# A change to a kernel

A Trainium2 kernel in Tile. Each change is traced through the code before it is run; then its result is given, and at the end why.

## The inputs

From the reference program:

~~~python
D_MODEL = 1024
BATCH = 1
SEQ = 512
DEPTH = 1
DEC_BATCH = 1
DEC_SEQ = 64
PAST_LEN = 512
CHUNK = 64
N_HEADS = 16
KV_HEADS = 4
HEAD_DIM = 64
GROUP = N_HEADS // KV_HEADS
WINDOW = 128
N_WIN_CHUNKS = WINDOW // CHUNK
BAND = WINDOW + CHUNK
CONV_W = 31
D_CONV = D_MODEL
D_FF = ((8 * D_MODEL // 3 + 255) // 256) * 256
NUM_BUCKETS = 32
MAX_DISTANCE = 128
EPS = 1e-6
NEG = -1e30
Q_W = N_HEADS * HEAD_DIM
KV_W = KV_HEADS * HEAD_DIM
IN_W = Q_W + 2 * KV_W + 2 * D_CONV + 2 * D_MODEL
kernel_name = "chunk_causal_hybrid_swa_conformer_step"
_drawn_inputs = setup_inputs
def setup_inputs(seed: int = 0) -> dict:
    key = jax.random.key(seed)
    ks = jax.random.split(key, 32)
    f32 = jnp.float32
    nrm = lambda k, s, sc: jax.random.normal(k, s, f32) * sc
    return {
        "x_prompt": nrm(ks[0], (BATCH, SEQ, D_MODEL), 1.0),
        "x_sample": nrm(ks[1], (DEC_BATCH, DEC_SEQ, D_MODEL), 1.0),
        "cache_k": nrm(ks[2], (DEPTH, DEC_BATCH, WINDOW, KV_HEADS, HEAD_DIM), 1.0),
        "cache_v": nrm(ks[3], (DEPTH, DEC_BATCH, WINDOW, KV_HEADS, HEAD_DIM), 1.0),
        "cache_conv": nrm(ks[4], (DEPTH, DEC_BATCH, CONV_W - 1, D_CONV), 0.5),
        "c_prompt": nrm(ks[5], (BATCH, D_MODEL), 1.0),
        "c_sample": nrm(ks[6], (DEC_BATCH, D_MODEL), 1.0),
        "rel_table": nrm(ks[7], (NUM_BUCKETS, N_HEADS), 0.5),
        "w_ada": nrm(ks[8], (DEPTH, D_MODEL, 6 * D_MODEL), 0.5 * D_MODEL ** -0.5),
        "b_ada": nrm(ks[9], (DEPTH, 6 * D_MODEL), 0.01),
        "norm1_g": 1.0 + nrm(ks[10], (DEPTH, D_MODEL), 0.02),
        "norm2_g": 1.0 + nrm(ks[11], (DEPTH, D_MODEL), 0.02),
        "w_in": nrm(ks[12], (DEPTH, D_MODEL, IN_W), D_MODEL ** -0.5),
        "sink": nrm(ks[13], (DEPTH, N_HEADS), 0.5),
        "w_attn_out": nrm(ks[14], (DEPTH, Q_W, D_MODEL), Q_W ** -0.5),
        "dw_w": nrm(ks[15], (DEPTH, CONV_W, D_CONV), CONV_W ** -0.5),
        "dw_b": nrm(ks[16], (DEPTH, D_CONV), 0.01),
        "conv_ln_g": 1.0 + nrm(ks[17], (DEPTH, D_CONV), 0.02),
        "conv_ln_b": nrm(ks[18], (DEPTH, D_CONV), 0.01),
        "w_conv_out": nrm(ks[19], (DEPTH, D_CONV, D_MODEL), D_CONV ** -0.5),
        "w_out": nrm(ks[20], (DEPTH, D_MODEL, D_MODEL), D_MODEL ** -0.5),
        "w_ffn_up": nrm(ks[21], (DEPTH, D_MODEL, 2 * D_FF), D_MODEL ** -0.5),
        "w_ffn_down": nrm(ks[22], (DEPTH, D_FF, D_MODEL), D_FF ** -0.5),
        "final_g": 1.0 + nrm(ks[23], (D_MODEL,), 0.02),
    }
def setup_inputs(seed=0):
    import zlib
    import numpy as np
    out = dict(_drawn_inputs(seed))
    spreads = {}
    factors = {'rel_table': 5.102,
     'b_ada': 3.868,
     'norm1_g': 2.773,
     'norm2_g': 8.0,
     'sink': 64.0,
     'dw_b': 8.0,
     'conv_ln_g': 23.231,
     'conv_ln_b': 46.683,
     'final_g': 8.078}
    for name, (base, spread) in spreads.items():
        noise = np.random.default_rng([zlib.crc32(name.encode()), seed]).standard_normal(out[name].shape)
        drawn = base * np.exp(spread * noise) if base else spread * noise
        out[name] = __import__('jax').numpy.asarray(drawn.astype(out[name].dtype))
    for name, factor in factors.items():
        out[name] = (out[name] * factor).astype(out[name].dtype)
    return out
~~~

## The kernel

This version passes the check below. Parts that the changes do not touch are left out, as marked.

~~~python
import math
from contextlib import ExitStack, contextmanager
import numpy as np
import concourse.bass as bass
import concourse.tile as tile
from concourse import mybir
from concourse._compat import with_exitstack
from concourse.masks import make_identity
F32 = mybir.dt.float32
BF16 = mybir.dt.bfloat16
F32R = mybir.dt.float32r
AF = mybir.ActivationFunctionType
ALU = mybir.AluOpType
PSUM = bass.MemoryType.PSUM
DRAM = bass.MemoryType.DRAM
P = 128
D = 1024
KT = D // P
NS = 64
NP = 512
NT = NS + NP
CA = 320
CB = NT - CA
HALF = ((0, CA), (CA, NT))
SEG = (((0, NS, 1), (NS, CA, 0)), ((CA, NT, 0),))
NCH = NT // 64
DFF = 2816
FT = DFF // P
CW = 31
HIST = CW - 1
ZW = HIST + NS + HIST + NP
YW = NT + HIST
EPS = 1e-6
WINDOW = 128
BAND = WINDOW + 64
NB_KEYS = WINDOW + NT
NBLK = NB_KEYS // 64
V_N1, V_N2, V_NF, V_LG, V_LB, V_DB, V_BA, V_DW, V_SK, V_CT = 0, 8, 16, 24, 32, 40, 48, 96, 344, 352
V_W = 368
SH1, SC1, GT1, SH2, SC2, GT2 = 0, 8, 16, 24, 32, 40
N_EARLY = 4
SIDE = 5
LOADS = (0, -1, 1, 2, 3, -2, 4, 5, 6, 7)
ROW_SH = (0,)
COL_SH = tuple(k for k in range(KT) if k not in ROW_SH)
ENG = mybir.EngineType
TAPS = [2, 1, 1]
N_GLU = [("g", i) if s == 0 else ("a", i) for i in range(8) for s in range(2)]
N_P0 = [("v", 0), ("k", 0)] + [("q", i) for i in range(4)]
N_P1 = [("v", 1), ("k", 1)] + [("q", 4 + i) for i in range(4)]
N_GA = [("ga", i) for i in range(8)]
N_GB = [("gb", i) for i in range(8)]
N_IN = N_GLU + N_P0 + N_P1 + N_GB[:N_EARLY] + N_GA + N_GB[N_EARLY:]
@with_exitstack
def layer_kernel(ctx: ExitStack, tc: tile.TileContext, a):
    nc = tc.nc
    cp = ctx.enter_context(tc.tile_pool(name="cp", bufs=1))
    ps = ctx.enter_context(tc.tile_pool(name="ps", bufs=1, space=PSUM))
    dr = ctx.enter_context(tc.tile_pool(name="dr", bufs=1, space=DRAM))
    def sb(shape, tag, dt=F32, bufs=1):
        return cp.tile(shape, dt, tag=tag, name=tag, bufs=bufs)
    def bank(tag):
        return ps.tile([P, 512], F32, tag=tag, name=tag)
    def bank2(tag):
        return ps.tile([P, 2, 512], F32, tag=tag, name=tag)
    vec = sb([P, V_W], "vec")
    nc.sync.dma_start(out=vec, in_=a["vec"])
    one = sb([P, P], "one")
    nc.vector.memset(one, 1.0)
    crow = []
    for g in range(2):
        t = sb([P, D], f"kv{2 + g}")
        (nc.vector if g else nc.gpsimd).memset(t, 0.0)
        nc.sync.dma_start(out=t[0:1], in_=a["crow"][:, D * g : D * g + D])
        crow.append(t)
    ident = sb([P, P], "ident")
    make_identity(nc, ident)
# ... lines 78 to 86 left out
    nc.vector.memset(epsc, EPS)
    def rstd_rows(out, sqs, n, mk, whole=True):
        c = {CA: 80, CB: 128}[n]
        m = n // c
        st = out[:c, 504 : 504 + m]
        rs = sb([P, 4], "rs", bufs=2)[:c, :m]
        dgs = []
        def zero():
            nc.tensor.matmul(st, lhsT=one1[:, :c], rhs=zc[0:1].to_broadcast([1, m]), start=True, stop=False)
        def add(sq, last):
            for j in range(m):
                nc.tensor.matmul(
                    st[:, j : j + 1], lhsT=sq[:, j * c : j * c + c], rhs=ones[:, 0:1], start=False, stop=last and j == m - 1
                )
        def root():
            nc.scalar.activation(out=rs, in_=st, func=AF.Sqrt, bias=epsc[:c])
            nc.vector.reciprocal(out=rs, in_=rs)
            dg = mk()[:c, :n].rearrange("p (j x) -> p j x", x=c)
            dgs.append(dg)
            for j in range(m):
                if j % 2:
                    nc.scalar.activation(out=dg[:, j], in_=ident[:c, :c], func=AF.Copy, scale=rs[:, j : j + 1])
                else:
                    nc.vector.tensor_scalar(out=dg[:, j], in0=ident[:c, :c], scalar1=rs[:, j : j + 1], scalar2=None, op0=ALU.mult)
        def spread():
            for j in range(m):
                nc.tensor.matmul(out[:, j * c : j * c + c], lhsT=one[:c], rhs=dgs[0][:, j], start=True, stop=True)
            return out[:, :n]
        zero()
        if not whole:
            return add, root, spread
        for i, sq in enumerate(sqs):
            add(sq, i == len(sqs) - 1)
        root()
        return spread()
    def shift_split(x, o, hi, lo, f, h):
        for s0, s1, g in SEG[h]:
            xs = x[:, s0 - o : s1 - o]
            nc.scalar.activation(out=hi[:, s0:s1], in_=xs, func=AF.Identity, bias=ada[:, f, g : g + 1])
            nc.vector.scalar_tensor_tensor(
                out=lo[:, s0:s1], in0=xs, scalar=ada[:, f, g : g + 1], in1=hi[:, s0:s1].bitcast(F32),
                op0=ALU.add, op1=ALU.subtract,
            )
    def vcol(o, i):
        return vec[:, o + i : o + i + 1]
    ada = sb([P, 48, 2], "ada")
# ... lines 133 to 141 left out
    DCH = ((0, 8), (8, 16), (16, 22))
# ... lines 143 to 145 left out
    units = []
    for i, (key, _, nk) in enumerate(chunks):
        for k0 in range(0, nk, 4):
# ... lines 149 to 153 left out
    RAW, SPL = 3, 4
    hold = {}
    def load_raw():
        i = state["raw"]
        key, src, nk = chunks[i]
        t = sb([P, KT, P], "wraw", bufs=RAW)
        nc.sync.dma_start(out=t[:, :nk], in_=src)
        raws[i] = t
        state["raw"] = i + 1
    def split_unit():
        i, key, k0, n = units[state["unit"]]
# ... lines 165 to 173 left out
        nc.scalar.copy(out=hi, in_=src)
        nc.gpsimd.tensor_sub(out=lo, in0=src, in1=hi.bitcast(F32))
        split[key, k0] = (hi, lo)
        state["unit"] += 1
    def weights(key, ahead=2):
        while state["unit"] <= min(len(units) - 1, last_unit[key] + ahead):
            split_unit()
        while state["raw"] < min(len(chunks), units[last_unit[key]][0] + 1 + RAW):
            load_raw()
        def w(k, whole=False):
            hi, lo = split[key, k // 4 * 4]
            return hi.rearrange("p k n -> p (k n)") if whole else (hi[:, k % 4], lo[:, k % 4])
        return w
    def mm3(out, w, k, xh, xl, first, last):
        hi, lo = w(k)
        nc.tensor.matmul(out, lhsT=hi, rhs=xh, start=first, stop=False)
        nc.tensor.matmul(out, lhsT=hi, rhs=xl, start=False, stop=False)
        nc.tensor.matmul(out, lhsT=lo, rhs=xh, start=False, stop=last)
    mmtags = {"l": ["m0", "m1"], "i": 0}
    def mmbank():
        l = mmtags["l"]
        mmtags["i"] += 1
        return bank(l[mmtags["i"] % len(l)])
    def gemm(key, xs, halves=(0, 1)):
        out = []
        for h in halves:
            w = weights(key, 1 + h)
            b = mmbank()
            n = HALF[h][1] - HALF[h][0]
            for k in range(KT):
                xh, xl = xs(k, h)
                mm3(b[:, :n], w, k, xh, xl, k == 0, k == KT - 1)
            out.append(b[:, :n])
        return out
    with tc.tile_pool(name="sp", bufs=1) as sp:
        def st(shape, tag, dt=F32, bufs=1):
            return sp.tile(shape, dt, tag=tag, name=tag, bufs=bufs)
        wat = {}
        def load_wat(k):
# ... lines 213 to 223 left out
            wat[k] = t
        def load_first(k0):
            for i in range(SIDE):
                nc.sync.dma_start(out=raws[i][:, k0 : k0 + 4], in_=a["w_in"][i][:, k0 : k0 + 4])
        def in_pair(tags):
            return tuple(sb([P, 4, P], t, F32R) for t in tags)
        def in_kv(j):
            t = sb([P, 2, 4, P], f"kv{j}", F32R)
            return t[:, 0], t[:, 1]
# ... lines 233 to 251 left out
        FULL = ((0, NS, 1), (NS, NT, 0))
        cdram = dr.tile([2, D], F32, tag="cdram", name="cdram")
# ... lines 254 to 260 left out
        ssum = sb([P, NT], "gbr0")
        rstd = sb([P, NT], "gbr2")
        def ada_cols(out, wt, cbt, dumps, gs=(0, 1)):
            for g in gs:
                nc.vector.scalar_tensor_tensor(
                    out=dumps[g], in0=wt, scalar=1.0, in1=cbt[:, g], op0=ALU.mult, op1=ALU.mult,
                    accum_out=out[:, g : g + 1],
                )
        def scales(which, src, bias, norm, k0, k1):
            for k in range(k0, k1):
                nc.vector.scalar_tensor_tensor(
                    out=sc_a[:, which, k], in0=src[:, k], scalar=bias[:, k : k + 1],
                    in1=vcol(norm, k).to_broadcast([P, 2]), op0=ALU.add, op1=ALU.mult,
                )
        def ada_col(k, i0, i1):
            if k in ROW_SH:
                return
            for i in range(i0, i1):
                nc.tensor.matmul(
                    cols[:, 2 * k : 2 * k + 2], lhsT=wat[k][1][:, i], rhs=ct[:, i], start=i == 0, stop=i == KT - 1
                )
        def make_t(k):
            for s0, s1, g in FULL:
                nc.vector.scalar_tensor_tensor(
                    out=xt[k][:, s0:s1], in0=xt[k][:, s0:s1], scalar=sc_a[:, 0, k, g : g + 1],
                    in1=rstd[:, s0:s1], op0=ALU.mult, op1=ALU.mult,
                )
        def shift(k):
            f = SH1 + k
            src = cols[:, 2 * k : 2 * k + 2]
            if k in ROW_SH:
                src = ada[:, f]
                ada_cols(src, wat[k][1], cb, dumps)
            nc.vector.tensor_scalar_add(out=ada[:, f], in0=src, scalar1=vcol(V_BA, f))
        def make_h(k):
            f = SH1 + k
            make_t(k)
            for s0, s1, g in FULL:
                nc.scalar.activation(
                    out=hh[k][:, s0:s1], in_=xt[k][:, s0:s1], func=AF.Identity, bias=ada[:, f, g : g + 1]
                )
            for s0, s1, g in FULL:
                nc.vector.scalar_tensor_tensor(
                    out=hl[k][:, s0:s1], in0=xt[k][:, s0:s1], scalar=ada[:, f, g : g + 1],
                    in1=hh[k][:, s0:s1].bitcast(F32), op0=ALU.add, op1=ALU.subtract,
                )
# ... lines 307 to 319 left out
        with tc.manual_schedule(engines={ENG.PE, ENG.DVE, ENG.Activation, ENG.Pool}):
            nc.scalar.activation(out=ct, in_=vec[:, V_CT : V_CT + 16].rearrange("p (k g) -> p k g", g=2), func=AF.Silu)
            nc.vector.tensor_scalar_add(out=bsc, in0=vec[:, V_BA + SC1 : V_BA + SC1 + 8], scalar1=1.0)
            def broadcast(g):
                t = bank2("cva" if g else "sa")
                for j in range(2):
                    nc.tensor.matmul(
                        t[:, j], lhsT=one, rhs=crow[g][:, 512 * j : 512 * j + 512], start=True, stop=True
                    )
                nc.scalar.activation(out=cb[:, g], in_=t.rearrange("p a b -> p (a b)"), func=AF.Silu)
# ... lines 330 to 350 left out
            def keep_up(n):
                for _ in range(n):
                    nc.tensor.matmul(idle, lhsT=zr.to_broadcast([P, P]), rhs=zr.to_broadcast([P, 512]), start=True, stop=True)
            keep_up(6)
            parts_ = [rstd_rows(outs[h], None, c1 - c0, lambda h=h: sb([P, CA], f"gbr{1 - h}" if h else "lsum"), False) for h, (c0, c1) in enumerate(HALF)]
# ... lines 356 to 379 left out
            for k in range(KT):
# ... lines 381 to 389 left out
                for _ in range({1: 3, 2: 2}.get(k, 0)):
                    split_unit()
        nc.sync.dma_start(out=cdram.rearrange("g d -> (g d)").unsqueeze(0), in_=cb[0:1].rearrange("p g d -> p (g d)"))
    def hx(k, h):
        c0, c1 = HALF[h]
        return hh[k][:, c0:c1], hl[k][:, c0:c1]
    zt = [sb([P, ZW], f"z{i}") for i in range(8)]
    cc = sb([P, 8, HIST], "gbr1")
    nc.sync.dma_start(out=cc, in_=a["ccT"])
    for i in range(8):
        nc.gpsimd.tensor_copy(out=zt[i][:, 0:HIST], in_=cc[:, i])
        nc.gpsimd.memset(zt[i][:, HIST + NS : 2 * HIST + NS], 0.0)
    ncv = sb([P, 8, 2, HIST], "ncv")
    mid = ctx.enter_context(ExitStack())
    ap_ = mid.enter_context(tc.tile_pool(name="ap", bufs=1))
    def at(shape, tag, dt=F32, bufs=1):
        return ap_.tile(shape, dt, tag=tag, name=tag, bufs=bufs)
    Z_P = 2 * HIST + NS
    sgs = {}
    def evac_g(h, b):
        c0, c1 = HALF[h]
        if h == 0:
            sgs[0] = at([P, NT], "sv")
        nc.scalar.activation(out=sgs[0][:, c0:c1], in_=b, func=AF.Sigmoid)
    def evac_a(i, h, b):
        z, s = zt[i], sgs[0]
        if h == 0:
            nc.vector.tensor_mul(out=z[:, HIST : HIST + NS], in0=b[:, :NS], in1=s[:, :NS])
            nc.vector.tensor_mul(out=z[:, Z_P : Z_P + CA - NS], in0=b[:, NS:CA], in1=s[:, NS:CA])
            nc.gpsimd.tensor_copy(out=ncv[:, i, 1], in_=z[:, NS : NS + HIST])
        else:
            nc.vector.tensor_mul(out=z[:, Z_P + CA - NS : ZW], in0=b, in1=s[:, CA:NT])
            nc.gpsimd.tensor_copy(out=ncv[:, i, 0], in_=z[:, ZW - HIST : ZW])
            if i:
                pending.append(i)
    pending, active = [], []
    cvtags = {"l": ["cva", "sa"]}
    def run_bg(n):
        for _ in range(n):
            while pending and len(active) < len(cvtags["l"]):
                used = [c[2] for c in active]
                tag = [t for t in cvtags["l"] if t not in used]
                if not tag:
                    break
                active.append([pending.pop(0), 0, tag[0]])
            if not active:
                return
            c = active.pop(0)
            conv_tap(*c)
            c[1] += 1
            if c[1] < CW:
                active.append(c)
    cvt = {}
    done = []
    def conv_done(i, acc):
        nc.scalar.copy(out=zt[i][:, 0:NS], in_=acc[:, 0:NS])
        nc.scalar.copy(out=zt[i][:, NS:NT], in_=acc[:, NS + HIST : YW])
        done.append(i)
        if len(done) == 2:
            ln["sum"] = sb([P, NT], "lsum")
            nc.gpsimd.tensor_add(out=ln["sum"], in0=zt[done[0]][:, :NT], in1=zt[i][:, :NT])
        elif len(done) > 2:
            nc.gpsimd.tensor_add(out=ln["sum"], in0=ln["sum"], in1=zt[i][:, :NT])
    ln = {}
    def conv_tap(i, j, tag):
        if j == 0:
            cvt[i] = bank2(tag)
        acc = cvt[i].rearrange("p a b -> p (a b)")[:, :YW]
        src = zt[i][:, j : j + YW]
        w = vcol(V_DW, i * CW + j)
        if j == 0:
            nc.vector.tensor_scalar(out=acc, in0=src, scalar1=w, scalar2=vcol(V_DB, i), op0=ALU.mult, op1=ALU.add)
        else:
            nc.vector.scalar_tensor_tensor(out=acc, in0=src, scalar=w, in1=acc, op0=ALU.mult, op1=ALU.add)
        if j == CW - 1:
            conv_done(i, acc)
    pbg = []
    def run_pbg(n):
        for _ in range(min(n, len(pbg))):
            pbg.pop(0)()
    def pool_tap(i, j):
        src = zt[i][:, j : j + YW]
        w = vcol(V_DW, i * CW + j)
        if j == 0:
            cvt[i] = sb([P, YW], "gbr0")
            nc.scalar.activation(out=cvt[i], in_=src, func=AF.Identity, scale=w, bias=vcol(V_DB, i))
            return
        t = at([P, YW], ("ph", "pl")[j % 2])
        nc.scalar.activation(out=t, in_=src, func=AF.Copy, scale=w)
        nc.gpsimd.tensor_add(out=cvt[i], in0=cvt[i], in1=t)
        if j == CW - 1:
            conv_done(i, cvt[i])
    tab = at([32, 16], "tab")
    nc.sync.dma_start(out=tab, in_=a["rel_table"])
    oneh = at([32, 256], "bias0", bufs=2)
    nc.sync.dma_start(out=oneh, in_=a["onehot"])
    rb = bank("s2")
    nc.tensor.matmul(rb[0:16, 0:256], lhsT=tab, rhs=oneh, start=True, stop=True)
    rbs = at([16, 255], "bias1", bufs=2)
    nc.scalar.mul(rbs, rb[0:16, 0:255], -1.0)
    rbd = dr.tile([16, 64 * 255], F32, tag="rbd", name="rbd")
    nc.sync.dma_start(
        out=rbd.rearrange("h (q r) -> h q r", r=255),
        in_=rbs.unsqueeze(1).to_broadcast([16, 64, 255]),
    )
    pbg.extend([(lambda t=t: pool_tap(0, t)) for t in range(CW)])
    for t in range(SIDE):
        for h in range(2):
            if accs[t][h] is None:
                continue
            if t % 2:
                evac_a(t // 2, h, accs[t][h])
            else:
                evac_g(h, accs[t][h])
    def proj(kind, i, halves=(0, 1)):
        for h in halves:
            b = gemm(("in", N_IN.index((kind, i))), hx, (h,))[0]
            if kind == "g":
                evac_g(h, b)
            elif kind == "a":
                evac_a(i, h, b)
            elif kind == "k":
                evac_k(i, h, b)
            elif kind == "v":
                evac_v(i, h, b)
            elif kind == "q":
                evac_q(i, h, b)
            else:
                j = i // 2 if kind == "ga" else gbs(i)
                if h == 0 and i % 2 == 0 and (kind == "ga" or i >= N_EARLY):
                    sigs[j] = sb([P, 2, NT], f"kv{j}")
                c0, c1 = HALF[h]
                o = sigs[j][:, i % 2, c0:c1] if j in sigs else None
                if kind == "gb" and i < N_EARLY:
                    if h == 0:
                        gbr[i] = sb([P, YW], f"gbr{i}") if i < 3 else at([P, NT], "sv")
                    nc.scalar.copy(out=gbr[i][:, c0:c1], in_=b)
                elif kind == "ga":
                    nc.scalar.copy(out=o, in_=b)
                else:
                    nc.scalar.activation(out=o, in_=b, func=AF.Sigmoid)
    sigs, gbr = {}, {}
    def gbs(i):
        return 4 + (i // 2 + 2) % 4
    mmtags["l"] = ["m0", "m1", "s2", "s3"]
    proj(*N_GLU[SIDE - 1], (1,))
    for t in N_GLU[SIDE:]:
        proj(*t)
        run_bg(7)
        run_pbg(3)
    ko = sb([P, 2, 192], "ko")
    vo = sb([P, 2, 192], "vo")
    ckv = sb([P, 2, 2, P], "ckv")
    nc.sync.dma_start(out=ckv, in_=a["ckv"])
    nc.sync.dma_start(out=a["o_cache"], in_=a["ckv_tail"])
    qh = [sb([P, NCH, 4, 64], f"qa{p}", F32R) for p in range(2)]
    ql = [sb([P, NCH, 4, 64], f"qa{2 + p}", F32R) for p in range(2)]
    kh, kl, vh, vl = ([None, None] for _ in range(4))
    nsink = at([P, 8], "nsink")
    nc.vector.tensor_scalar_mul(nsink, vec[:, V_SK : V_SK + 8], -1.0)
    def load_bias(p):
        out = []
        for u in range(2):
            t = at([P, 2, BAND], f"bias{u}", bufs=2)
            for i in range(2):
                for s in range(2):
                    hd = (2 * p + s) * 4 + 2 * u + i
                    src = rbd[hd, 63 : 63 + 254 * 64].rearrange("(q r) -> q r", r=254)[:, :BAND]
                    nc.sync.dma_start(out=t[64 * i : 64 * i + 64, s], in_=src)
            out.append(t)
        return out
    def kv_store(p):
        kh[p] = sb([P, 2, NB_KEYS], f"kv{4 * p}", F32R)
        kl[p] = sb([P, 2, NB_KEYS], f"kv{4 * p + 1}", F32R)
        vh[p] = sb([P, NBLK, P], f"kv{4 * p + 2}", F32R)
        vl[p] = sb([P, NBLK, P], f"kv{4 * p + 3}", F32R)
        for t in (kh[p], kl[p]):
            nc.gpsimd.memset(t[0:64, 1].bitcast(F32), 0.0)
            nc.gpsimd.memset(t[64:128, 0].bitcast(F32), 0.0)
        for t in (vh[p], vl[p]):
            nc.gpsimd.memset(t[0:64, :, 64:128].bitcast(F32), 0.0)
            nc.gpsimd.memset(t[64:128, :, 0:64].bitcast(F32), 0.0)
        put_k(p, ckv[:, 0, p], 0)
        put_v(p, ckv[:, 1, p].rearrange("p (j d) -> p j d", d=64), 0, 2, compact=True)
    def put_k(p, src, c0):
        n = src.shape[-1]
        for s in range(2):
            r = slice(64 * s, 64 * s + 64)
            dst = kh[p][r, s, c0 : c0 + n]
            nc.scalar.copy(out=dst, in_=src[r])
            nc.vector.tensor_sub(out=kl[p][r, s, c0 : c0 + n], in0=src[r], in1=dst.bitcast(F32))
    def put_v(p, src, b0, n, compact=False):
        for s in range(2):
            r = slice(64 * s, 64 * s + 64)
            x = src[r] if compact else src[r, :, 64 * s : 64 * s + 64]
            dst = vh[p][r, b0 : b0 + n, 64 * s : 64 * s + 64]
            nc.scalar.copy(out=dst, in_=x)
            nc.vector.tensor_sub(out=vl[p][r, b0 : b0 + n, 64 * s : 64 * s + 64], in0=x, in1=dst.bitcast(F32))
    def evac_kv_out(t, p, h, b):
        if h == 0:
            nc.scalar.copy(out=t[:, p, 0:64], in_=b[:, 0:64])
        else:
            nc.scalar.copy(out=t[:, p, 64:192], in_=b[:, CB - 128 : CB])
    def evac_k(p, h, b):
        put_k(p, b, WINDOW + HALF[h][0])
        evac_kv_out(ko, p, h, b)
    vds = {}
    def evac_v(p, h, b):
        if h == 0:
            vds[0] = at([P, NCH, 2, 64], "sv")
        vd = vds[0]
        c0, c1 = HALF[h][0] // 64, HALF[h][1] // 64
        nc.scalar.copy(
            out=vd[:, c0:c1],
            in_=b.rearrange("p (c t) -> p c t", t=64).unsqueeze(2).to_broadcast([P, c1 - c0, 2, 64]),
        )
        evac_kv_out(vo, p, h, b)
        for c in range(c0, c1, 4):
            late.append(lambda c=c, n=min(4, c1 - c): turn_v(p, vd, c, n))
    late = []
    def turn_v(p, vd, c, n):
        t = bank("s3")
        for x in range(n):
            nc.tensor.transpose(t[:, x * P : (x + 1) * P], vd[:, c + x].rearrange("p a b -> p (a b)"), ident)
        put_v(p, t[:, : n * P].rearrange("p (c x) -> p c x", x=P), 2 + c, n)
    def evac_q(j, h, b):
        p, i = j // 4, j % 4
        c0, c1 = HALF[h]
        src = b.rearrange("p (c t) -> p c t", t=64)
        dh = qh[p][:, c0 // 64 : c1 // 64, i]
        nc.scalar.activation(out=dh, in_=src, func=AF.Copy, scale=-0.125)
        nc.vector.scalar_tensor_tensor(
            out=ql[p][:, c0 // 64 : c1 // 64, i], in0=src, scalar=-0.125, in1=dh.bitcast(F32),
            op0=ALU.mult, op1=ALU.subtract,
        )
    def chunk_range(ch):
        b0 = 0 if ch == 0 else max(3, ch)
        j0 = 0 if ch <= 0 else max(0, 3 - ch)
        return b0, j0
    biases, sps, probs, pts = {}, {}, {}, {}
    def scores(p, ch, u):
        b0, j0 = chunk_range(ch)
        n = (3 - j0) * 64
        o = j0 * 64
        s = bank("s2")
        sv = s[:, : 2 * n].rearrange("p (s k) -> p s k", s=2)
        k0 = b0 * 64
        lh = qh[p][:, ch, 2 * u : 2 * u + 2].rearrange("p a b -> p (a b)")
        ll = ql[p][:, ch, 2 * u : 2 * u + 2].rearrange("p a b -> p (a b)")
        nc.tensor.matmul(sv, lhsT=lh, rhs=kh[p][:, :, k0 : k0 + n], start=True, stop=False)
        nc.tensor.matmul(sv, lhsT=ll, rhs=kh[p][:, :, k0 : k0 + n], start=False, stop=False)
        nc.tensor.matmul(sv, lhsT=lh, rhs=kl[p][:, :, k0 : k0 + n], start=False, stop=True)
        nm = at([P, 2], "nm", bufs=4)
        den = at([P, 2], "den", bufs=4)
        e = at([P, 2, BAND + 1], f"e{u}")
        nc.vector.tensor_copy(out=e[:, :, BAND], in_=nsink[:, 4 * p + 2 * u : 4 * p + 2 * u + 2])
        for x in range(2):
            c = 4 * p + 2 * u + x
            nc.vector.tensor_tensor_reduce(
                out=e[:, x, o:BAND], in0=sv[:, x], in1=biases[p][u][:, x, o:BAND], scale=1.0,
                scalar=nsink[:, c : c + 1], op0=ALU.add, op1=ALU.min, accum_out=nm[:, x : x + 1],
            )
            nc.scalar.activation(
                out=e[:, x, o:], in_=e[:, x, o:], func=AF.Exp, scale=-1.0,
                bias=nm[:, x : x + 1], accum_out=den[:, x : x + 1],
            )
        probs[u] = (e, den)
    def normalise(p, ch, u):
        _, j0 = chunk_range(ch)
        e, den = probs[u]
        pn = at([P, 3, 2, 64], "pn", bufs=2)
        nc.vector.reciprocal(out=den, in_=den)
        for x in range(2):
            nc.gpsimd.tensor_scalar(
                out=pn[:, j0:3, x], in0=e[:, x, j0 * 64 : BAND].rearrange("p (j t) -> p j t", t=64),
                scalar1=den[:, x : x + 1], scalar2=0.0, op0=ALU.mult, op1=ALU.add,
            )
        probs[u] = pn
    def transposes(p, ch, u):
        _, j0 = chunk_range(ch)
        if u == 0:
            pts[0] = bank2("sa").rearrange("p a b -> p (a b)")[:, : 3 * 256].rearrange("p (j u x) -> p j u x", u=2, x=P)
        for j in range(j0, 3):
            nc.tensor.transpose(pts[0][:, j, u], probs[u][:, j].rearrange("p a b -> p (a b)"), ident)
    def parts(ch):
        _, j0 = chunk_range(ch)
        pt = pts[0]
        ph = at([P, 3, 2, P], "ph", F32R)
        pl = at([P, 3, 2, P], "pl", F32R)
        nc.scalar.copy(out=ph[:, j0:3], in_=pt[:, j0:3])
        nc.vector.tensor_sub(out=pl[:, j0:3], in0=pt[:, j0:3], in1=ph[:, j0:3].bitcast(F32))
        return ph, pl
    def values(p, ch, ph, pl):
        b0, j0 = chunk_range(ch)
        o = bank("s3")[:, :256]
        for j in range(j0, 3):
            blk = b0 + j - j0
            hi = ph[:, j].rearrange("p u x -> p (u x)")
            lo = pl[:, j].rearrange("p u x -> p (u x)")
            nc.tensor.matmul(o, lhsT=vh[p][:, blk], rhs=hi, start=j == j0, stop=False)
            nc.tensor.matmul(o, lhsT=vh[p][:, blk], rhs=lo, start=False, stop=False)
            nc.tensor.matmul(o, lhsT=vl[p][:, blk], rhs=hi, start=False, stop=j == 2)
        src = o.rearrange("p (i t) -> p i t", t=64)
        nc.scalar.copy(out=qh[p][:, ch], in_=src)
        nc.vector.tensor_sub(out=ql[p][:, ch], in0=src, in1=qh[p][:, ch].bitcast(F32))
    kv_store(0)
    kv_store(1)
    mmtags["l"] = ["m0", "m1", "s2"]
    for t in N_P0:
        proj(*t)
        if late and t[0] != "v":
            late.pop(0)()
        run_bg(6)
        run_pbg(2)
    mmtags["l"] = ["m0", "m1"]
    cvtags["l"] = ["cva"]
    while any(c[2] == "sa" for c in active):
        run_bg(1)
    run_pbg(len(pbg))
    fill = [(kind, i, (h,)) for kind, i in N_P1 + N_GB[:N_EARLY] + N_GA for h in range(2)]
    for p in range(2):
        biases[p] = load_bias(p)
    steps = [(p, ch, u) for p in range(2) for ch in range(NCH) for u in range(2)]
    rest = [j for j, st_ in enumerate(steps) if st_[2]]
    free = len(steps) - len(fill)
    gaps = [rest[(2 * j + 1) * len(rest) // (2 * free)] for j in range(free)]
    pv = {}
    with tc.manual_schedule(engines={ENG.PE, ENG.DVE, ENG.Activation, ENG.Pool}):
        for j, (p, ch, u) in enumerate(steps):
            last = steps[j - 1] if j else None
            job = fill.pop(0) if j not in gaps else None
            if job:
                weights(("in", N_IN.index(job[:2])), 1 + job[2][0])
            scores(p, ch, u)
            run_bg(TAPS[0])
            normalise(p, ch, u)
            if job:
                proj(*job)
            run_bg(TAPS[1 + u])
            if late and j > 1 and u == 0:
                late.pop(0)()
            if last:
                transposes(*last)
                if last[2]:
                    pv[0] = last[:2] + parts(last[1])
            if u == 1 and j > 1:
                values(*pv.pop(0))
        proj("gb", N_EARLY, (0,))
        transposes(*steps[-1])
        pv[0] = steps[-1][:2] + parts(steps[-1][1])
        proj("gb", N_EARLY, (1,))
        values(*pv.pop(0))
    for i in range(N_EARLY):
        j = gbs(i)
        if i % 2 == 0:
            sigs[j] = sb([P, 2, NT], f"kv{j}")
        nc.scalar.activation(out=sigs[j][:, i % 2], in_=gbr[i][:, :NT], func=AF.Sigmoid)
    nc.sync.dma_start(out=a["o_k"], in_=ko)
    nc.sync.dma_start(out=a["o_v"], in_=vo)
    nc.sync.dma_start(out=a["o_conv"], in_=ncv)
    run_pbg(len(pbg))
    mid.close()
    with tc.tile_pool(name="lp", bufs=1) as lp:
        def lt(shape, tag, dt=F32, bufs=1):
            return lp.tile(shape, dt, tag=tag, name=tag, bufs=bufs)
        cb2 = lt([P, 2, D], "cb2")
        nc.sync.dma_start(out=cb2.rearrange("p g d -> p (g d)"),
                            in_=cdram.rearrange("g d -> (g d)").partition_broadcast(P))
        dump2 = lt([P, D], "dump2", BF16)
        ada_todo = []
        for j, f in enumerate([GT1 + k for k in range(8)] + [SH2 + k for k in range(8)] + [SC2 + k for k in range(8)] + [GT2 + k for k in range(8)]):
            ada_todo.append((KT + len(ROW_SH) + j, f))
        def ada_bg():
            j, f = ada_todo.pop(0)
            t = lt([P, D], "wat2", bufs=2)
            nc.sync.dma_start(out=t, in_=a["w_ada_n"][j])
            ada_cols(ada[:, f], t, cb2, [dump2, dump2])
            nc.vector.tensor_scalar_add(out=ada[:, f], in0=ada[:, f], scalar1=vcol(V_BA, f))
        mmtags["l"] = ["m0", "m1", "s2", "s3"]
        def ln_mean():
            mu = bank2("sa")
            for h, (c0, c1) in enumerate(HALF):
                nc.tensor.matmul(mu[:, h, : c1 - c0], lhsT=ones, rhs=ln["sum"][:, c0:c1], start=True, stop=True)
            ln["mu"] = mu
        def ln_center(i):
            for h, (c0, c1) in enumerate(HALF):
                nc.vector.tensor_sub(out=zt[i][:, c0:c1], in0=zt[i][:, c0:c1], in1=ln["mu"][:, h, : c1 - c0])
            q = lt([P, NT], "ltmp", bufs=2) if 0 < i < 7 else sb([P, NT], "lsum" if i == 0 else "gbr0")
            nc.scalar.activation(out=q, in_=zt[i][:, :NT], func=AF.Square)
            if i % 7 == 0:
                ln.setdefault("sq", []).append(q)
            else:
                nc.gpsimd.tensor_add(out=ln["sq"][0], in0=ln["sq"][0], in1=q)
        def ln_rstd():
            var = bank2("cva")
            ln["r"] = [
                rstd_rows(var[:, h], [t[:, c0:c1] for t in ln["sq"]], c1 - c0, lambda: lt([P, NT], "ltmp", bufs=2))
                for h, (c0, c1) in enumerate(HALF)
            ]
        ch_, cl_ = [None] * 8, [None] * 8
        def ln_out(i):
            ch_[i], cl_[i] = sb([P, NT], f"h{i}", F32R), sb([P, NT], f"h{8 + i}", F32R)
            z = zt[i][:, :NT]
            for h, (c0, c1) in enumerate(HALF):
                nc.vector.tensor_mul(out=z[:, c0:c1], in0=z[:, c0:c1], in1=ln["r"][h])
            g = lt([P, NT], "ltmp", bufs=2)
            nc.scalar.activation(out=g, in_=z, func=AF.Sigmoid, scale=vcol(V_LG, i), bias=vcol(V_LB, i))
            nc.vector.tensor_scalar(out=z, in0=z, scalar1=vcol(V_LG, i), scalar2=vcol(V_LB, i), op0=ALU.mult, op1=ALU.add)
            nc.vector.tensor_mul(out=g, in0=g, in1=z)
            nc.scalar.copy(out=ch_[i], in_=g)
            nc.vector.tensor_sub(out=cl_[i], in0=g, in1=ch_[i].bitcast(F32))
        def att(k, h):
            p, i = k // 4, k % 4
            c0, c1 = HALF[h]
            return qh[p][:, c0 // 64 : c1 // 64, i], ql[p][:, c0 // 64 : c1 // 64, i]
        while pending or active:
            run_bg(1)
        ln_mean()
        for n in range(N_EARLY + 1, 8):
            proj("gb", n)
        for n in range(8):
            ln_center(n)
        ln_rstd()
        for n in range(8):
            b = gemm(("ao", n), att)
            g = sigs[n // 2][:, n % 2]
            nc.scalar.activation(out=g, in_=g, func=AF.Sigmoid)
            for h, (c0, c1) in enumerate(HALF):
                nc.vector.tensor_mul(out=g[:, c0:c1], in0=b[h], in1=g[:, c0:c1])
            ln_out(n)
        for _ in range(8):
            ada_bg()
        def cx(k, h):
            c0, c1 = HALF[h]
            return ch_[k][:, c0:c1], cl_[k][:, c0:c1]
        mq = [sb([P, 4, NT], f"qa{i}", F32R) for i in range(4)]
        mh = [mq[k // 4][:, k % 4] for k in range(8)]
        ml = [mq[2 + k // 4][:, k % 4] for k in range(8)]
        def in_kv(j, part):
            if part == 0:
                kvw[j] = [sb([P, 2, 4, P], f"kv{2 * j + x}", F32R) for x in range(2)]
            return kvw[j][0][:, part], kvw[j][1][:, part]
        kvw = {}
        for j in range(4):
            for part in range(2):
                hold[("wo", 2 + j), 4 * part] = lambda j=j, part=part: in_kv(j, part)
        for n in range(8):
            b = gemm(("co", n), cx)
            ya = sigs[n // 2][:, n % 2]
            g = sigs[gbs(n)][:, n % 2]
            for h, (c0, c1) in enumerate(HALF):
                nc.vector.tensor_mul(out=g[:, c0:c1], in0=b[h], in1=g[:, c0:c1])
                m = lt([P, CA], "ltmp", bufs=2)
                nc.vector.tensor_add(out=m[:, : c1 - c0], in0=ya[:, c0:c1], in1=g[:, c0:c1])
                nc.scalar.copy(out=mh[n][:, c0:c1], in_=m[:, : c1 - c0])
                nc.vector.tensor_sub(out=ml[n][:, c0:c1], in0=m[:, : c1 - c0], in1=mh[n][:, c0:c1].bitcast(F32))
            for _ in range(3):
                ada_bg()
        scales(1, ada[:, SC2 : SC2 + 8], one[:, 0:8], V_N2, 0, 8)
    fp = ctx.enter_context(tc.tile_pool(name="fp", bufs=1))
    def ft(shape, tag, dt=F32, bufs=1):
        if tag.startswith("gbr"):
            return sb(shape, tag, dt)
        return fp.tile(shape, dt, tag=tag, name=tag, bufs=bufs)
# ... lines 854 to 858 left out
    x1 = []
# ... lines 860 to 863 left out
    def mx(k, h):
        c0, c1 = HALF[h]
        return mh[k][:, c0:c1], ml[k][:, c0:c1]
    def residual(n, h, b, kind, ssq, base=None):
        c0, c1 = HALF[h]
        for s0, s1, g in SEG[h]:
            nc.vector.scalar_tensor_tensor(
                out=x1[n][:, s0:s1], in0=b[:, s0 - c0 : s1 - c0], scalar=ada[:, kind + n, g : g + 1],
                in1=x1[n][:, s0:s1], op0=ALU.mult, op1=ALU.add,
            )
        q = sb([P, CA], ("ko", "vo")[h]) if n == 0 else ft([P, CA], "sq", bufs=3)
        nc.scalar.activation(out=q[:, : c1 - c0], in_=x1[n][:, c0:c1], func=AF.Square)
        if n % 7 == 0:
            ssq.append(q)
        else:
            nc.gpsimd.tensor_add(out=ssq[0][:, : c1 - c0], in0=ssq[0][:, : c1 - c0], in1=q[:, : c1 - c0])
    def half_rstd(h, ssq, tag):
        n = HALF[h][1] - HALF[h][0]
        return rstd_rows(bank(tag), [t[:, :n] for t in ssq], n, lambda: sb([P, CA], "lsum"))
    h2 = [sb([P, NT], f"h{i}", F32R) for i in range(16)]
    def make_h2(k, h, r):
        c0, c1 = HALF[h]
        x = ft([P, CA], "xh", bufs=2)
        for s0, s1, g in SEG[h]:
            nc.vector.scalar_tensor_tensor(
                out=x[:, s0 - c0 : s1 - c0], in0=x1[k][:, s0:s1], scalar=sc_a[:, 1, k, g : g + 1],
                in1=r[:, s0 - c0 : s1 - c0], op0=ALU.mult, op1=ALU.mult,
            )
        shift_split(x, c0, h2[k], h2[8 + k], SH2 + k, h)
# ... lines 893 to 902 left out
    def h2x(k, h):
        c0, c1 = HALF[h]
        return h2[k][:, c0:c1], h2[8 + k][:, c0:c1]
    fparts = []
    kvf = {}
    def halves(t):
        return [t[:, :CA], t[:, CA:NT]]
    for i in range(FT):
        if i < 8:
            if i % 4 == 0:
                fq = [sb([P, 4, NT], f"qa{i // 4 + 2 * x}", F32R) for x in range(2)]
            fparts.append([halves(fq[x][:, i % 4]) for x in range(2)])
        elif i < 16:
            j = i - 8
            if j % 2 == 0:
                for x in range(2):
                    kvf[j + x] = sb([P, 2 * NT + CB], f"kv{j + x}", F32R)
            fparts.append([halves(kvf[j - j % 2 + x][:, (j % 2) * NT :]) for x in range(2)])
        elif i < 20:
            t = ft([P, 2, CA], f"fx{i}", F32R)
            fparts.append([[t[:, x], kvf[2 * (i - 16) + x][:, 2 * NT :]] for x in range(2)])
        else:
            fparts.append([halves(ft([P, NT], t, F32R)) for t in xtags[2 * i - 36 : 2 * i - 34]])
    for i in range(FT):
        sil = []
        for h, b in enumerate(gemm(("fg", i), h2x)):
            n = HALF[h][1] - HALF[h][0]
            s = ft([P, CA], "tmp", bufs=3)[:, :n]
            nc.scalar.activation(out=s, in_=b, func=AF.Silu)
            sil.append(s)
        for h, b in enumerate(gemm(("fu", i), h2x)):
            s = sil[h]
            nc.vector.tensor_mul(out=s, in0=b, in1=s)
            nc.scalar.copy(out=fparts[i][0][h], in_=s)
            nc.vector.tensor_sub(out=fparts[i][1][h], in0=s, in1=fparts[i][0][h].bitcast(F32))
    ssqs = [[], []]
    rf = [None, None]
    def finals(h):
        c0, c1 = HALF[h]
        r = half_rstd(h, ssqs[h], "sa" if h else "cva")
        for k in range(8):
            nc.vector.scalar_tensor_tensor(
                out=x1[k][:, c0:c1], in0=x1[k][:, c0:c1], scalar=vcol(V_NF, k), in1=r, op0=ALU.mult, op1=ALU.mult,
            )
            nc.sync.dma_start(out=a["o_y"][:, k, c0:c1], in_=x1[k][:, c0:c1])
    for n in range(8):
        ws = [weights(("fd", n, j)) for j in range(3)]
        for h, (c0, c1) in enumerate(HALF):
            b = mmbank()[:, : c1 - c0]
            for k in range(FT):
                j = k // 8
                mm3(b, ws[j], k - 8 * j, fparts[k][0][h], fparts[k][1][h], k == 0, k == FT - 1)
            residual(n, h, b, GT2, ssqs[h])
            if n == 7:
                finals(h)
def rel_buckets():
    rel = np.arange(256, dtype=np.int64) - (WINDOW + 63)
    nb, max_exact = 16, 8
    n = np.abs(rel)
    nf = np.maximum(n, 1).astype(np.float32)
    large = max_exact + (
        np.log(nf / np.float32(max_exact)) / np.float32(math.log(128 / max_exact)) * np.float32(nb - max_exact)
    ).astype(np.int32)
    large = np.minimum(large, nb - 1)
    return np.where(rel > 0, nb, 0) + np.where(n < max_exact, n, large)
def kernel(**inputs):
    import concourse.bacc as bacc
    from concourse.bass_utils import run_bass_kernel_spmd
    x = {k: np.asarray(v) for k, v in inputs.items()}
    cat = np.concatenate
    cont = np.ascontiguousarray
    def tiles(w):
        k, n = w.shape
        return cont(w.reshape(k // P, P, n // P, P).transpose(2, 1, 0, 3))
    def cols(v):
        return v.reshape(-1, P).T
# ... lines 979 to 984 left out
    order = []
    for kind, i in N_IN:
        order.append(qcols[P * i : P * i + P] if kind == "q" else start[kind] + P * i + np.arange(P))
    w_in_t = tiles(w_in[:, cat(order)])
    w_up = x["w_ffn_up"][0]
    up_order = cat([o + P * i + np.arange(P) for i in range(FT) for o in (0, DFF)])
    w_ada = x["w_ada"][0]
    w_ada_k = tiles(cat([w_ada[:, P * (f + k) : P * (f + k + 1)] for k in COL_SH for f in (SH1,)], axis=1))
# ... lines 993 to 1032 left out
    for k, v in arrays.items():
        aps[k] = nc.dram_tensor(k, v.shape, mybir.dt.from_np(v.dtype), kind="ExternalInput").ap()
    for k, s in outs.items():
        aps[k] = nc.dram_tensor(k, s, F32, kind="ExternalOutput").ap()
# ... lines 1037 to 1041 left out
    tail = np.asarray(r["o_cache"])
    def kv(o, old):
        t = np.asarray(o).transpose(2, 1, 0).reshape(192, 4, 64)
        new_s = cat([old.reshape(64, 4, 64), t[:64]], axis=0)
        return cont(t[64:])[None, None], new_s[None, None]
# ... lines 1047 to 1053 left out
~~~

## The check

Each version is built for the chip and then run in the instruction-level simulator with its race detector on. The run must end, and the outputs must be finite and agree with the reference within bounds. A version can fail by a data race, a semaphore race, a deadlock, NaN or inf, wrong values, a read of memory that it has not written, or a refusal by the build. The simulator fills memory that was never written with NaN and refuses most reads of bytes that still belong to an earlier tile. Tile gives a tile its slot at its first write; tiles of one tag take their slots in the order in which the code first writes them, while other ready work may be reordered; a deadlock over slots is found when the kernel is built.

## Change 1, to the kernel above

~~~diff
--- before.py
+++ after.py
@@ -424,8 +424,8 @@
                 pending.append(i)
     pending, active = [], []
     cvtags = {"l": ["cva", "sa"]}
-    def run_bg(n):
-        for _ in range(n):
+    def run_bg(n, first=None):
+        for x in range(n):
             while pending and len(active) < len(cvtags["l"]):
                 used = [c[2] for c in active]
                 tag = [t for t in cvtags["l"] if t not in used]
@@ -434,6 +434,8 @@
                 active.append([pending.pop(0), 0, tag[0]])
             if not active:
                 return
+            if first and x % 3 < 2:
+                active.sort(key=lambda c: c[2] != first)
             c = active.pop(0)
             conv_tap(*c)
             c[1] += 1
@@ -695,14 +697,14 @@
     kv_store(0)
     kv_store(1)
     mmtags["l"] = ["m0", "m1", "s2"]
+    cvtags["l"] = ["cva"]
     for t in N_P0:
         proj(*t)
         if late and t[0] != "v":
             late.pop(0)()
-        run_bg(6)
+        run_bg(6, "sa")
         run_pbg(2)
     mmtags["l"] = ["m0", "m1"]
-    cvtags["l"] = ["cva"]
     while any(c[2] == "sa" for c in active):
         run_bg(1)
     run_pbg(len(pbg))
@@ -739,11 +741,14 @@
         pv[0] = steps[-1][:2] + parts(steps[-1][1])
         proj("gb", N_EARLY, (1,))
         values(*pv.pop(0))
-    for i in range(N_EARLY):
-        j = gbs(i)
-        if i % 2 == 0:
-            sigs[j] = sb([P, 2, NT], f"kv{j}")
-        nc.scalar.activation(out=sigs[j][:, i % 2], in_=gbr[i][:, :NT], func=AF.Sigmoid)
+        for i in range(N_EARLY):
+            j = gbs(i)
+            if i % 2 == 0:
+                sigs[j] = sb([P, 2, NT], f"kv{j}")
+            nc.scalar.activation(out=sigs[j][:, i % 2], in_=gbr[i][:, :NT], func=AF.Sigmoid)
+        for i in range(8):
+            g = sigs[i // 2][:, i % 2]
+            nc.scalar.activation(out=g, in_=g, func=AF.Sigmoid)
     nc.sync.dma_start(out=a["o_k"], in_=ko)
     nc.sync.dma_start(out=a["o_v"], in_=vo)
     nc.sync.dma_start(out=a["o_conv"], in_=ncv)
@@ -813,7 +818,6 @@
         for n in range(8):
             b = gemm(("ao", n), att)
             g = sigs[n // 2][:, n % 2]
-            nc.scalar.activation(out=g, in_=g, func=AF.Sigmoid)
             for h, (c0, c1) in enumerate(HALF):
                 nc.vector.tensor_mul(out=g[:, c0:c1], in0=b[h], in1=g[:, c0:c1])
             ln_out(n)
@@ -935,26 +939,65 @@
             nc.vector.tensor_mul(out=s, in0=b, in1=s)
             nc.scalar.copy(out=fparts[i][0][h], in_=s)
             nc.vector.tensor_sub(out=fparts[i][1][h], in0=s, in1=fparts[i][0][h].bitcast(F32))
+    def in_h(j):
+        return tuple(sb([P, 4, P], f"h{2 * j + x}", F32R) for x in range(2))
+    dn = [(u[1], u[2], u[3]) for u in units if u[1][0] == "fd" and u[1][1] > 0]
+    for j, (key, k0, n) in enumerate(dn):
+        hold[key, k0] = lambda j=j % 8, n=n: tuple(t[:, :n] for t in in_h(j))
     ssqs = [[], []]
-    rf = [None, None]
-    def finals(h):
-        c0, c1 = HALF[h]
-        r = half_rstd(h, ssqs[h], "sa" if h else "cva")
+    def down(n, h, ws, k0=0, k1=FT):
+        for k in range(k0, k1):
+            j = k // 8
+            c0, c1 = HALF[h]
+            mm3(accs[h][:, : c1 - c0], ws[j], k - 8 * j, fparts[k][0][h], fparts[k][1][h], k == 0, k == FT - 1)
+    for n in range(7):
+        ws = [weights(("fd", n, j)) for j in range(3)]
+        accs = [mmbank(), mmbank()]
+        for h, (c0, c1) in enumerate(HALF):
+            down(n, h, ws)
+            residual(n, h, accs[h][:, : c1 - c0], GT2, ssqs[h])
+    ws = [weights(("fd", 7, j)) for j in range(3)]
+    accs = [mmbank(), mmbank()]
+    rst = [rstd_rows(bank(("cva", "sa")[h]), None, c1 - c0, lambda: ft([P, CA], "xh", bufs=2), False)
+           for h, (c0, c1) in enumerate(HALF)]
+    def stats(h, i):
+        n = HALF[h][1] - HALF[h][0]
+        rst[h][0](ssqs[h][i][:, :n], i == 1)
+    with tc.manual_schedule(engines={ENG.PE, ENG.DVE, ENG.Activation, ENG.Pool}):
+        nc.scalar.activation(out=sb([P, 4], "rs", bufs=2)[:, 0:1], in_=ssqs[0][0][:, 0:1], func=AF.Sqrt)
+        down(7, 0, ws)
+        residual(7, 0, accs[0][:, :CA], GT2, ssqs[0])
+        stats(0, 0)
+        down(7, 1, ws, 0, 4)
+        stats(0, 1)
+        rst[0][1]()
+        stats(1, 0)
+        down(7, 1, ws, 4, 9)
+        r = rst[0][2]()
         for k in range(8):
             nc.vector.scalar_tensor_tensor(
-                out=x1[k][:, c0:c1], in0=x1[k][:, c0:c1], scalar=vcol(V_NF, k), in1=r, op0=ALU.mult, op1=ALU.mult,
+                out=x1[k][:, :CA], in0=x1[k][:, :CA], scalar=vcol(V_NF, k), in1=r, op0=ALU.mult, op1=ALU.mult,
             )
-            nc.sync.dma_start(out=a["o_y"][:, k, c0:c1], in_=x1[k][:, c0:c1])
-    for n in range(8):
-        ws = [weights(("fd", n, j)) for j in range(3)]
-        for h, (c0, c1) in enumerate(HALF):
-            b = mmbank()[:, : c1 - c0]
-            for k in range(FT):
-                j = k // 8
-                mm3(b, ws[j], k - 8 * j, fparts[k][0][h], fparts[k][1][h], k == 0, k == FT - 1)
-            residual(n, h, b, GT2, ssqs[h])
-            if n == 7:
-                finals(h)
+            nc.sync.dma_start(out=a["o_y"][:, k, :CA], in_=x1[k][:, :CA])
+        for k in range(5, 7):
+            nc.scalar.activation(out=x1[k][:, CA:], in_=x1[k][:, CA:], func=AF.Copy, scale=vcol(V_NF, k))
+        down(7, 1, ws, 9, FT)
+        residual(7, 1, accs[1][:, :CB], GT2, ssqs[1])
+        stats(1, 1)
+        rst[1][1]()
+        r = rst[1][2]()
+        y = sb([P, 8, CB], "qa1")
+        for k in (0, 1, 2, 3, 4, 7):
+            nc.vector.scalar_tensor_tensor(
+                out=y[:, k], in0=x1[k][:, CA:], scalar=vcol(V_NF, k), in1=r, op0=ALU.mult, op1=ALU.mult,
+            )
+            if k == 0:
+                rc = ft([P, CA], "xh", bufs=2)[:, :CB]
+                nc.scalar.copy(out=rc, in_=r)
+                for k in range(5, 7):
+                    nc.gpsimd.tensor_mul(out=y[:, k], in0=x1[k][:, CA:], in1=rc)
+            for k0, k1 in {0: [(0, 1)], 2: [(1, 3), (5, 7)], 4: [(3, 5)], 7: [(7, 8)]}.get(k, []):
+                nc.sync.dma_start(out=a["o_y"][:, k0:k1, CA:], in_=y[:, k0:k1])
 def rel_buckets():
     rel = np.arange(256, dtype=np.int64) - (WINDOW + 63)
     nb, max_exact = 16, 8
~~~

### Trace

1. The diff in order.
 - `run_bg` gains `first`, and sorts `active` on two trips of three.
 - `cvtags["l"] = ["cva"]` moves ahead of the `N_P0` loop, which calls `run_bg(6, "sa")`. Banks `cva` and `sa`.
 - The `gbr` sigmoids move into the manual block. The eight `sigs[i // 2]` sigmoids join them and leave the `ao` loop. Tags `kv0..3`, `kv6`, `kv7`, `gbr0..2`, `sv`.
 - `in_h`, `dn` and `hold` place split weights of `fd` n>0 in tags `h0..h15`.
 - `finals` and its loop become `down`, a loop over n<7 and a manual block for n=7. Tags `rs`, `xh`, `cva`, `sa`, `qa1`; output `o_y`.

2. Can conv bank `sa` still be busy when `transposes` takes it? The GLU loop runs 11 trips of 7 taps, 77 in all. Channels 1 and 2 use 62 and the last 15 give channel 3 (`cva`) 8 and channel 4 (`sa`) 7. In `N_P0`, 6 × 6 = 36 taps run. Trips with x%3 equal to 0 and 1 take `sa`, giving 24, so channel 4 reaches 31 exactly. Channel 3 gets 12 and stands at 20. While two are active, `len(active) < 1` is false and nothing new starts. The retained `while any(c[2] == "sa" ...)` finds none. Left are 11 + 93 = 104 taps against 36 × 3 = 108 in the steps. Each channel's taps stay in order, and `conv_done` accepts channel 4 before 3.

3. Do the moved sigmoids have their data? `fill` holds 18 × 2 = 36 jobs for 36 steps, so `free` is 0 and all of `N_GA` is projected before the block's tail. `proj` writes `sigs[0..3]` by `nc.scalar.copy(out=o, in_=b)`. `gbs(0)` is 6 and `gbs(2)` is 7, so the new tiles take `kv6` and `kv7`, the old `vh[1]` and `vl[1]`. Their last readers are the matmuls of `values(*pv.pop(0))`, written just above. The `sv` tile behind `gbr[3]` is read before `mid.close()`. The second sigmoid left the `ao` loop, so it is applied once. Gates are right.

4. Can the `h` slots be overwritten or wait for ever? `DCH` gives chunks of 8, 8 and 6 row tiles, so 6 units per n; `dn` has 42. Before group n, `weights(("fd", n, 2))` goes two units further, so for n=1 indices 0..7 are split: eight pairs on tags `h0..h15`. For n=2 the indices reach 13; index 8 reuses pair 0, read by group 1, whose matmuls are already written. At n=7, indices 36..41 use pairs 4,5,6,7,0,1, earlier held by 28..33 of groups 5 and 6. None is waiting on a later reader. The tile is 512 words in a slot of at least 576. The last unit has n=2 and is cut by `t[:, :n]`. How `split_unit` consults `hold` is left out; the existing `("wo", ...)` entries have the same key form.

5. Does group 0 still need more than the `SPL` slots? Its six units are not held, and its matmuls lie outside a manual block, so ready matmuls for both halves can go ahead and free slots. Held units of group 1 use other tags, which adds no waiter on that ring. This closes in favour of the code.

6. Bank state in the final block. `rstd_rows(..., False)` issues `zero()` with `start=True` on columns 504..507 of `cva` and 504..505 of `sa`. `add` uses `start=False`. The Trainium skill's PSUM page states that a first matmul clears the bits of its own bank and quadrants only. `down` works in banks from `mmbank()`, so it clears neither. `spread` does start anew in `cva`, but only after `root` has read `st`, and it writes columns 0..319. The statistics survive.

7. Slots `rs` and `xh`. First writes of `rs`: the dummy Sqrt, then the two roots; the dummy tile has no reader and frees. `ssqs[0][0]` was written in `residual(0, ...)`, so the dummy reads real data. `xh`: two `dg` tiles, then `rc`, which takes the slot of the first `dg`, last read by `rst[0][2]()`. No cycle.

8. `y` on `qa1`: 8 × 256 × 4 = 8192 bytes against 4 × 576 × 4 = 9216. The old tile there is `fparts[4..7]`, last read in `down(7, 1, ws, 4, 9)`, earlier than the first write of `y`. The Pool products read `x1` and `rc`, both SBUF; `rc` exists because Pool cannot read PSUM. The scaling of `x1[5]` and `x1[6]` touches columns from `CA`, while the DMA reads columns below. The width of `x1` is set in left-out lines.

9. Are all eight blocks of `y` stored? By hand, the loop `for k in (0, 1, 2, 3, 4, 7)`:
 - First trip, k=0: `y[:, 0]` is computed, `if k == 0:` is entered and `rc` is copied. Then `for k in range(5, 7)` runs with the same name `k`, which is left at 6.
 - The lookup `{0: [(0, 1)], ...}.get(k, [])` follows with k=6. There is no key 6, so the list is empty and no DMA for (0, 1) is issued.
 - k=1: no entry. k=2: stores (1, 3) and (5, 7). k=3: none. k=4: (3, 5). k=7: (7, 8).
 Stored blocks are 1..7. Block 0 is not.

10. Does another line write `o_y[:, 0, 320:576]`? The first loop of the block stores `a["o_y"][:, k, :CA]`, columns 0..319. The old `finals(1)`, which covered `c0:c1` for h=1, was removed. So 128 × 256 output elements are never written, on every schedule. `y[:, 0]` is written and read by nobody, which by itself stops nothing at build.

11. How does it show? No instruction reads those DRAM bytes, so no uninitialised read is refused. The kernel ends and the output is compared. Never-written memory holds NaN, so `o_y` comes back with NaN in block 0, tokens 320 to 575. If output buffers were zero-filled, the same hole would be finite wrong values; the stated fill favours NaN.

12. Weighing: steps 2 to 8 found no race, cycle or space fault. The shadowed `k` is certain and independent of timing. The forecast is a run that ends with non-finite values in the output, with wrong finite values as the lesser alternative.

Verdict before the run: it produces NaN or inf (chance of passing: 3 in 100).

### Result

The version produced NaN or inf.

~~~text
output 0 (1, 512, 1024): relative error nan (under 2e-2 is asked for); farthest at (0, 256, 0): nan for 3.6667661666870117; 32768 of 524288 elements are not finite
output 1 (1, 64, 1024): relative error 3.748e-06 (under 2e-2 is asked for); farthest at (0, 45, 886): 13.435503005981445 for 13.435790061950684
output 2 (1, 1, 128, 4, 64): relative error 2.360e-06 (under 2e-2 is asked for); farthest at (0, 0, 17, 0, 13): 9.22566032409668 for 9.225726127624512
output 3 (1, 1, 128, 4, 64): relative error 2.392e-06 (under 2e-2 is asked for); farthest at (0, 0, 100, 0, 57): 11.48690128326416 for 11.486974716186523
output 4 (1, 1, 30, 1024): relative error 2.908e-06 (under 2e-2 is asked for); farthest at (0, 0, 2, 668): -7.684963226318359 for -7.685030937194824
output 5 (1, 1, 128, 4, 64): relative error 2.329e-06 (under 2e-2 is asked for); farthest at (0, 0, 119, 3, 57): -8.489368438720703 for -8.489421844482422
output 6 (1, 1, 128, 4, 64): relative error 2.345e-06 (under 2e-2 is asked for); farthest at (0, 0, 119, 3, 42): -10.793147087097168 for -10.793214797973633
output 7 (1, 1, 30, 1024): relative error 2.450e-06 (under 2e-2 is asked for); farthest at (0, 0, 21, 904): 7.458045959472656 for 7.458109378814697
~~~

## Trying a fix

Steps 9 and 10 found it: the inner `for k in range(5, 7)` leaves `k` at 6, so `y[:, 0]` is never stored. The 32768 non-finite elements are 128 × 256, first at token 256, which is column 320 less 64 sample tokens. The inner loop needs a name of its own.

~~~diff
--- before.py
+++ after.py
@@ -995,6 +995,6 @@
                 rc = ft([P, CA], "xh", bufs=2)[:, :CB]
                 nc.scalar.copy(out=rc, in_=r)
-                for k in range(5, 7):
-                    nc.gpsimd.tensor_mul(out=y[:, k], in0=x1[k][:, CA:], in1=rc)
+                for m in range(5, 7):
+                    nc.gpsimd.tensor_mul(out=y[:, m], in0=x1[m][:, CA:], in1=rc)
             for k0, k1 in {0: [(0, 1)], 2: [(1, 3), (5, 7)], 4: [(3, 5)], 7: [(7, 8)]}.get(k, []):
                 nc.sync.dma_start(out=a["o_y"][:, k0:k1, CA:], in_=y[:, k0:k1])
~~~

With `m` in the inner loop, `k` stays 0 at the lookup, and the store of (0, 1) is issued once; blocks 1 to 7 keep their stores. No tile or slot is added, only one DMA that reads `y[:, 0]` after its write. The run reached its end with every other element finite and the other outputs near 1e-6, so a hidden second fault could only sit in values of output 0 that the nan masked. Chance of passing: 95 in 100.

The patched version passed the check.

The run confirms that one store was missing and that output 0 is now within its bound; it was not run on a chip. The patch cures the fault, orders nothing extra and gives up no part of the change. The printed lines show no other place to mend.

## Why change 1 failed

The rule is Python's own, read from the kernel code: a `for` loop binds its name in the enclosing function, so an inner loop over the same name changes what later lines of that trip see. Before the change, `finals` computed and stored each block in one trip with no loop nested inside it.

A chip would be harmed too: the program lacks that DMA, so those output bytes keep whatever they held (not run).

The trace in hindsight. Step 9 decided the case and step 10 sized the hole. Recounted and holding: 77 and 36 taps, 24 for `sa`, 104 against 108, 36 jobs for 36 steps, 42 held units, 8192 against 9216 bytes. Steps 4 and 5 rested partly on the left-out `split_unit`, and step 8 left the width of `x1` open. Both runs ended with no race, refusal or deadlock reported, which settles the doubts about slots and ordering for the checker. The first run gave only nan as the relative error of output 0, so its finite values stood unproven until the patched version passed. The first result also settles step 11's choice between NaN and a zero fill.

To carry over. When a change nests a Python loop inside another and then selects output DMAs by the loop variable, follow that variable's value past the inner loop, and add up the stored ranges against the whole output.
